# A change to a kernel

A Trainium2 kernel in raw Bass. Each change is traced through the code before it is run; then its result is given, and at the end why.

## The inputs

From the reference program:

~~~python
D_MODEL = 1024
BATCH = 1
SEQ = 256
DEPTH = 2
DN_HEADS = 8
DN_DK = 128
DN_DV = 128
DN_CONV = 4
DN_CHUNK = 64
SB_HEADS = 8
SB_DH = 64
SB_BLOCK = 128
D_FF = 3584
N_EXPERTS = 8
TOP_K = 2
MOE_BLOCK = 128
EPS = 1e-6
N_DENSE = (DEPTH + 1) // 2
N_MOE = DEPTH // 2
N_BRANCH = 2
DN_QK = DN_HEADS * DN_DK
DN_V = DN_HEADS * DN_DV
SB_W = SB_HEADS * SB_DH
_WIDTHS = (2 * DN_QK + DN_V, DN_V, DN_HEADS, DN_HEADS, SB_W, SB_W, SB_W, N_BRANCH * D_MODEL)
IN_COLS = sum(_WIDTHS)
SPLIT_AT = tuple(int(s) for s in np.cumsum(_WIDTHS)[:-1])
N_A_LAYERS = DEPTH // 2
N_B_LAYERS = DEPTH - N_A_LAYERS
D_FF_2 = 2816
RMS_EPS = 1e-6
S5_GROUP_CH = 16
S5_GROUPS = D_MODEL // S5_GROUP_CH
S5_STATE = 64
DT_MIN = 0.001
DT_MAX = 0.1
N_HEADS = 16
HEAD_DIM = D_MODEL // N_HEADS
N_KV_HEADS = 4
Q_PER_KV = N_HEADS // N_KV_HEADS
CMP_LEN = 32
CMP_STRIDE = 16
CMP_HIDDEN = 2 * HEAD_DIM
SEL_LEN = 64
SEL_TOPN = 8
WIN = 512
WIN_QB = 128
SEL_QB = 64
N_BRANCH_2 = 3
ATTN_SCALE = HEAD_DIM ** -0.5
def setup_inputs(seed=0):
    out = dict(first_inputs(seed))
    for name, value in second_inputs(seed + 1).items():
        if name != "x":
            out[name + "_2"] = value
    return out
def setup_inputs(seed=0):
    import zlib
    import numpy as np
    out = dict(_drawn_inputs(seed))
    spreads = {}
    factors = {'dn_out_norm': 4.417,
     'router_b': 4.964,
     'ffn1_norm_2': 4.886,
     'mix_norm_2': 6.028,
     'ffn2_norm_2': 5.365,
     's5_a_re_2': 64.0,
     's5_a_im_2': 2.705,
     's5_log_dt_2': 2.775,
     's5_b_re_2': 3.764,
     's5_b_im_2': 3.806,
     's5_c_re_2': 3.769,
     's5_c_im_2': 3.762,
     'kv_norm_2': 8.0,
     'k_norm_cmp_2': 36.566,
     'k_norm_slc_2': 8.0,
     'k_norm_win_2': 8.0,
     'cmp_pos_k_2': 8.0,
     'q_norm_2': 8.0,
     'cmp_pos_v_2': 8.0}
    for name, (base, spread) in spreads.items():
        noise = np.random.default_rng([zlib.crc32(name.encode()), seed]).standard_normal(out[name].shape)
        drawn = base * np.exp(spread * noise) if base else spread * noise
        out[name] = __import__('jax').numpy.asarray(drawn.astype(out[name].dtype))
    for name, factor in factors.items():
        out[name] = (out[name] * factor).astype(out[name].dtype)
    return out
~~~

## The kernel

This version passes the check below. Parts that the changes do not touch are left out, as marked.

~~~python
from contextlib import ExitStack
import concourse.bass as bass
from concourse import mybir
import numpy as np
F32 = mybir.dt.float32
U32 = mybir.dt.uint32
F32R = mybir.dt.float32r
ALU = mybir.AluOpType
ACT = mybir.ActivationFunctionType
AX = mybir.AxisListType.X
P = 128
TOK = 256
NT = TOK // P
D = 1024
KT = D // P
# ... lines 16 to 20 left out
BLK1 = FF1 // 256
BLK2 = FF2 // 256
# ... lines 23 to 28 left out
RING = 6
UNIT = 2048
TWO_PI = 2 * np.pi
def columns(spec):
    at, out = 0, {}
# ... lines 34 to 48 left out
FIRST = 8
UN = columns([("ada0", FIRST), ("w_in0", 30), ("up0", 6), ("w_out0", 4), ("ffn", 3 * BLK1),
              ("w_in1", 30), ("up1", 6), ("w_out1", 4), ("moe", 3 * BLK1 * EXPERTS),
              ("ffn1_0", 3 * BLK2), ("glu", 4), ("ffn2_0", 3 * BLK2), ("kv", 6), ("ffn1_1", 3 * BLK2),
              ("q", 4), ("w_o", 4), ("ffn2_1", 3 * BLK2)])
# ... lines 54 to 60 stand in the diff
FINAL_NORM = 4
def program(nc, A):
    ctx = ExitStack()
    with ctx:
        def sb(name, cols, dt=F32):
            return ctx.enter_context(nc.sbuf_tensor(name, [P, cols], dt))
        sems = {}
        def sem(name):
            if name not in sems:
                sems[name] = ctx.enter_context(nc.semaphore(name))
            return sems[name]
        ATTENTION = dict(attn_vector=("bias_tab", "cmp_src", "kv_sq", "hid_t", "kv_copied", "kc_sq", "kv_ms", "kc_ms", "kv_read",
# ... lines 73 to 80 left out
        def mixer(name, l):
            for group, names in MIXER.items():
                if name in names:
                    return sem(group), l * len(names) + names.index(name) + 1
        def at(name, count, stage=0, total=None):
            return sem(name), stage * (TOTAL[name] if total is None else total) + count
        with ExitStack() as plain:
            ring = [plain.enter_context(nc.sbuf_tensor(f"ring{r}", [P, UNIT], F32)) for r in range(RING)]
        ring_low = [sb(f"ring_low{r}", UNIT, F32R) for r in range(RING)]
# ... lines 90 to 92 left out
        WORK = 28160
        HB, FSB, FGB = WORK, WORK + 2048, WORK + 3072
        with nc.sbuf_tensor("before_gathered", [P, 8192], F32), nc.sbuf_tensor("gathered", [P, 8192], F32) as GATHERED:
            pass
        with nc.sbuf_tensor("big", [P, WORK], F32) as BIG, nc.sbuf_tensor("tail", [P, 4096], F32) as TAIL:
            pass
        PARTS = sb("parts", WORK, F32R)
        TAIL_PARTS = sb("tail_parts", 4096, F32R)
        H = TAIL[:, 0:KT * TOK]
# ... lines 102 to 111 left out
        PS = ctx.enter_context(nc.psum_tensor("banks", [P, 8 * 512], F32))
        bank = [PS[:, b * 512:(b + 1) * 512] for b in range(8)]
# ... lines 114 to 127 left out
        PROJ, CONV, SC = 0, 15360, 21504
        Z_, SBQ, SBK, SBV, GATES = 24 * TOK, 32 * TOK, 36 * TOK, 40 * TOK, 44 * TOK
        SLOT = dict(A=0, B=2048, C=4096, D=SC, E=SC + 2048, F=SC + 4096)
        SQ0 = HB
        EG, WT, ST = FSB, FGB, HB
        LTS, UBUF = HB, SLOT["D"]
        OD, OSB = SLOT["E"], SLOT["F"]
        ZB, VT = CONV + 2048, HB + 1024
        SP = (FSB, CONV + 5120, SBQ, SBQ + 768)
# ... lines 137 to 149 left out
        QB, OB, LG, PT, CPT = 0, 2048, 4096, 10240, HB
# ... lines 151 to 161 left out
        def big(off, width, p0=0, pn=P):
            if off >= WORK:
                return TAIL[p0:p0 + pn, off - WORK:off - WORK + width]
            return BIG[p0:p0 + pn, off:off + width]
        def parts(off, width):
# ... lines 167 to 177 stand in the diff
        NORM_BANK = (7, 7, 0, 7, 7, 7, 0, 4, 0, None, 0, 7)
        ROOM2 = dict(ffn1_0=ROOM_S5, ffn2_0=ROOM_GLU, ffn1_1=ROOM_KV)
# ... lines 180 to 190 stand in the diff
        def turned(area, b):
            return parts(area + b % 2 * 512 + TOK, TOK)
        MOE = UN["moe"]
        XHL = ((22528, 23552), (26624, WORK))
        XSLOT = (XW, XW + UNIT, XW + 2 * UNIT, SEL)
# ... lines 196 to 203 left out
        def loop_rounds(blocks):
            return (blocks - 3) // 2
        tab_dram = A["tab"]
        MIX_UNITS = 12
        WEIGH_OPS = 9
# ... lines 209 to 233 left out
        def _(sp):
# ... lines 235 to 242 left out
            for n in range(RING, 2 * RING):
                sp.wait_ge(sem("unit_done"), n - RING + 1)
# ... lines 245 to 250 left out
            with sp.Fori(2, whole) as m:
                for r in range(RING):
                    sp.wait_ge(sem("unit_done"), m * RING + (r + 1 - RING))
                    sp.dma_start(ring[r][:, :], A["wall"][m * RING + (r + LATER)]).then_inc(sem(f"loaded{r}"), 16)
            for n in range(whole * RING, MOE):
                sp.wait_ge(sem("unit_done"), n - RING + 1)
                sp.dma_start(ring[n % RING][:, :], A["wall"][n + LATER]).then_inc(sem(f"loaded{n % RING}"), 16)
            def pair_half(q, i, unit, k_half):
                r = (MOE + q) % RING
                sp.wait_ge(sem("unit_done"), i * 84 + (MOE + q - RING + 1))
# ... lines 261 to 263 left out
            def expert_units(i, e):
                for b in range(BLK1):
# ... lines 266 to 274 left out
                    sp.wait_ge(sem("unit_done"), i * 84 + (MOE + q + 2 - RING + 1))
# ... lines 276 to 284 left out
            first = -(-rest // RING)
            for n in range(rest, first * RING):
                sp.wait_ge(sem("unit_done"), n - RING + 1)
                sp.dma_start(ring[n % RING][:, :], A["wall"][n + LATER]).then_inc(sem(f"loaded{n % RING}"), 16)
            units = UN["width"]
            whole = units // RING
            with sp.Fori(first, whole) as m:
                for r in range(RING):
                    sp.wait_ge(sem("unit_done"), m * RING + (r + 1 - RING))
                    sp.dma_start(ring[r][:, :], A["wall"][m * RING + (r + LATER)]).then_inc(sem(f"loaded{r}"), 16)
            for n in range(whole * RING, units):
                sp.wait_ge(sem("unit_done"), n - RING + 1)
# ... lines 297 to 302 left out
        def _(pe):
# ... lines 304 to 307 left out
            def cols_unit(n, dst, kt=KT, tiles=2, src=H, rounds=0, width=TOK, src_off=0, normed=None, quarter=None):
                arrived(n, rounds)
                for t in range(tiles):
                    for k in range(kt):
                        if normed is not None and t == 0:
                            pe.wait_ge(*at("normed", k + 1, normed))
                        if quarter is not None and t == 0 and k % 2 == 0:
                            pe.wait_ge(*quarter(k // 2 + 1))
                        mm = pe.matmul(dst(t), tile(n, k * tiles + t),
# ... lines 317 to 324 stand in the diff
                        pe.wait_ge(*at("norm_sq", t // 2 + 1, SUMMED.index(i)))
                    mm = pe.matmul(half(b, 0), ones, big(SQ0 + t * TOK, TOK), start=(t == 0), stop=(t == KT - 1))
                mm.then_inc(sem("norm_sum"), 1)
            def ada():
                for n in range(FIRST):
# ... lines 330 to 337 left out
                    mm.then_inc(sem("unit_done"), 1)
# ... lines 339 to 353 left out
            def ada_later(first, count, o, col):
                pe.wait_ge(sem("ada_weighed"), (first + count) * WEIGH_OPS)
                for n in range(count):
                    for t in range(2):
                        c = col + 2 * n + t
                        mm = pe.matmul(o[:, c:c + 1], ada_sum(first + n)[:, t * P:(t + 1) * P], ones[:, 0:1], start=True, stop=True)
                mm.then_inc(sem("ada_summed"), 1)
            def product(o, high, low, in_high, in_low, start, stop, **kw):
# ... lines 362 to 375 stand in the diff
                    for k in range(KT):
                        beta_gates(l, k)
                with pe.Fori(0, 3) as i:
                    for u in range(RING):
                        pe.wait_ge(sem("evac"), l * 30 + i * RING + u + 1)
                        pe.wait_ge(sem("w_low"), i * RING + (SPLITS[f"w_in{l}"] + u + 1))
                        cols_split(UN[f"w_in{l}"] + u, lambda t: half(u, t), ROOM_MIX, f"w_in{l}" if u == 0 else None)
                for p in range(18, PROJECTIONS):
                    pe.wait_ge(sem("evac"), l * 30 + p + 1)
                    pe.wait_ge(sem("w_low"), SPLITS[f"w_in{l}"] + p + 1)
                    cols_split(UN[f"w_in{l}"] + p, lambda t: half(p % RING, t), ROOM_MIX)
# ... lines 387 to 395 left out
            def qkc(which, h, n):
                return big(CONV + (which * HEADS + h) * TOK + n * P, P)
            def delta(l):
                pe.wait_ge(sem("evac"), l * 30 + 36)
                pe.wait_ge(sem("con_rest"), CON_PARTS * 16)
                pe.wait_ge(*mixer("gu", l))
# ... lines 402 to 406 left out
                pe.wait_ge(*mixer("cum_read", l))
# ... lines 408 to 503 left out
                pe.wait_ge(*mixer("vnew0", l))
# ... lines 505 to 515 left out
                pe.wait_ge(*mixer("state", l))
                pe.wait_ge(*at("z_out", 6, l, 8))
                for h in range(HEADS):
                    o = bank[4 + h // 4][:, (h % 4) * P:(h % 4 + 1) * P]
                    pe.matmul(o, big(SLOT["F"] + (8 + h) * P, P), big(SLOT["D"] + (8 + h) * P, P), start=True, stop=False)
                    mm = pe.matmul(o, big(WT + h * P, P), big(ST + h * P, P), start=False, stop=True)
                mm.then_inc(mixer("vnew_ps1", l)[0], 1)
                pe.wait_ge(*mixer("q_dec", l))
                pe.wait_ge(*mixer("vt_out", l))
                pe.wait_ge(*mixer("vnew1", l))
                for h in range(HEADS):
                    o = bank[h // 2]
                    c = (h % 2) * TOK
                    pe.matmul(o[:, c:c + P], big(SLOT["A"] + h * P, P), big(SLOT["B"] + h * P, P), start=True, stop=True)
                    pe.matmul(o[:, c + P:c + 2 * P], big(ST + h * P, P), qkc(0, h, 1), start=True, stop=False)
                    mm = pe.matmul(o[:, c + P:c + 2 * P], big(SLOT["A"] + (8 + h) * P, P), big(SLOT["B"] + (8 + h) * P, P),
# ... lines 532 to 545 left out
            def stick(l):
                for h in range(HEADS):
                    if h % 2 == 0:
                        pe.wait_ge(*at("stick_p", h // 2 + 1, l, 4))
                    p0 = 64 * (h % 2)
                    o = bank[2 + h // 4][p0:p0 + 64, ((h // 2) % 2) * TOK:((h // 2) % 2 + 1) * TOK]
                    pe.matmul(o, big(VT + h * 64, 64), big(ZB + h * 384, TOK), start=True, stop=False)
                    mm = pe.matmul(bank[2 + h // 4][p0:p0 + 64, ((h // 2) % 2) * TOK + P:((h // 2) % 2 + 1) * TOK],
                                   big(VT + 512 + h * 64, 64), big(ZB + h * 384 + TOK, P), start=False, stop=True)
                mm.then_inc(mixer("stick_ps", l)[0], 1)
# ... lines 556 to 570 stand in the diff
                    for t in range(2):
                        for k in range(k0, k0 + 4):
                            if t == 0 and k % 2 == 0:
                                pe.wait_ge(*at("mixed", k // 2 + 1, l, 4))
                            mm = pe.matmul(half(0, t), tile(n, k * 2 + t), big(SLOT["D"] + k * TOK, TOK), start=(k == 0 and t == 0),
# ... lines 576 to 582 stand in the diff
                    for o in range(KT):
                        mm = pe.matmul(half(4 + o // 2, o % 2), ring[n % RING][:, (f * KT + o) * P:(f * KT + o + 1) * P],
                                       FG[:, par2 * 512 + f * TOK:par2 * 512 + (f + 1) * TOK],
                                       start=(first and f == 0 and o % 2 == 0), stop=True, skip_group_check=True)
                mm.then_inc(sem("unit_done"), 1)
            def slots_up(i, q, k_half, block, xh, xl):
# ... lines 589 to 591 left out
                for kk in range(4):
                    k = 4 * k_half + kk
                    mm = product(bank[block % 2][:, :], parts(xh + k * P, P), parts(xl + k * P, P),
                                 view(PARTS, slot_at(q) + kk * TOK, [[1024, 2], [1, TOK]]),
                                 view(ring_low[r], kk * TOK, [[1024, 2], [1, TOK]]), k == 0, k == KT - 1)
                mm.then_inc(sem("unit_done"), 1)
            def slots_down(i, q, block, b, acc):
# ... lines 599 to 601 left out
                high = parts(slot_at(q), UNIT)
                for f in range(2):
                    for c in range(2):
                        w = slice(f * 1024 + c * 512, f * 1024 + (c + 1) * 512)
                        mm = product(bank[acc + c][:, :], turned(FSB, b)[:, f * P:(f + 1) * P],
                                     turned(FGB, b)[:, f * P:(f + 1) * P], high[:, w], ring_low[r][:, w],
                                     b == 0 and f == 0, True, skip_group_check=True)
                mm.then_inc(sem("unit_done"), 1)
# ... lines 610 to 674 left out
            def dense_up(i, q, block):
# ... lines 676 to 683 left out
                mm.then_inc(sem("unit_done"), 2)
# ... lines 685 to 710 left out
            def ffn_split(name, blocks, base, room):
                n, sp0, b0 = UN[name], SPLITS[name], SPLIT_BLOCKS[name]
                def step(p, i=0):
# ... lines 714 to 719 left out
                    pe.wait_ge(sem("w_low"), i * RING + (sp0 + p + 1))
# ... lines 721 to 724 left out
                    else:
# ... lines 726 to 744 left out
                        mm.then_inc(sem("unit_done"), 1)
# ... lines 746 to 764 left out
            for l in range(LAYERS):
# ... lines 766 to 796 left out
                pe.wait_ge(sem("count"), 1)
# ... lines 798 to 818 left out
            def glu_row(k):
                pe.wait_ge(sem("y_gelu"), k + 1)
                for u in range(2):
# ... lines 822 to 827 left out
                    if k == KT - 1:
                        mm.then_inc(sem("unit_done"), 1)
# ... lines 830 to 1006 left out
        def _(ve):
            def lk(ins):
                link(ve, "vector_step", ins)
            def tt(out, a, b, op):
                return ve.tensor_tensor(out, a, b, op)
            def norm_v(i, scale_off, shift, dst=None, split=None, room=ROOM):
                dst = H if dst is None else dst
                def h_low(c):
                    ve.wait_ge(*at("h_high", c + 1, INPUTS[split]))
                    if split[:4] == "w_in":
                        ve.wait_ge(*at("ba", c + 1, i // 2))
                    tt(parts(HB + c * 512, 512), H[:, c * 512:(c + 1) * 512], parts(h_high(room) + c * 512, 512).bitcast(F32),
                       ALU.subtract).then_inc(sem("h_low"), 1)
# ... lines 1020 to 1032 left out
            def w_low(n, count, room, i=0):
                ve.wait_ge(sem("w_high"), i * RING + count)
                r = n % RING
                tt(ring_low[r][:, :], ring[r][:, :], parts(w_high(room, n), UNIT).bitcast(F32), ALU.subtract)\
                    .then_inc(sem("w_low"), 1)
            def ffn_split_v(name, blocks, base, room, beside=None):
                n, sp0, b0 = UN[name], SPLITS[name], SPLIT_BLOCKS[name]
                def step(p, i=0):
                    which, b = unit_role(p)
                    g = (b % 2) * 512
                    if which == 1:
                        ve.wait_ge(sem("silu"), i * 2 + (base + b + 1))
                        ve.wait_ge(sem("unit_done"), i * RING + (n + p + 1))
# ... lines 1046 to 1065 left out
            def slots_low(i, q):
                ve.wait_ge(sem("x_high"), i * 84 + (q + 1))
                r = (MOE + q) % RING
                tt(ring_low[r][:, :], ring[r][:, :], parts(slot_at(q), UNIT).bitcast(F32), ALU.subtract).then_inc(sem("x_low"), 1)
# ... lines 1070 to 1074 left out
            def slots_gate(i, q, block):
                g = block % 2 * 512
                ve.wait_ge(sem("silu"), i * 28 + (BLK1 + block + 1))
                ve.wait_ge(sem("unit_done"), i * 84 + (MOE + q + 1))
# ... lines 1079 to 1141 left out
            def dense_gate(i, q, block):
                g = block % 2 * 512
                ve.wait_ge(sem("silu"), i * 28 + (BLK1 + block + 1))
                ve.wait_ge(sem("unit_done"), i * 84 + (MOE + q + 1))
                tt(FG[:, g:g + 512], FS[:, g:g + 512], bank[2 * (block % 2) + 1][:, :], ALU.mult).then_inc(sem("gated"), 1)
            def dense_expert_v(i, e):
# ... lines 1148 to 1152 left out
                ve.wait_ge(sem("unit_done"), i * 84 + (MOE + last + 1))
# ... lines 1154 to 1228 left out
            def weigh(u, done, rounds):
                ve.wait_ge(sem(f"loaded{u}"), rounds * 16 + 16 * (done // RING + 1))
                if not (isinstance(rounds, int) and done < 2):
                    ve.wait_ge(sem("unit_done"), rounds * RING + (done - 1))
                for k in range(KT):
# ... lines 1234 to 1237 left out
                    else:
                        ve.wait_ge(sem("weighted"), rounds * (RING * KT) + (done * KT + k - 1))
                        ve.scalar_tensor_tensor(acc, w, ADA_C[:, k:k + 1], acc, ALU.mult, ALU.add).then_inc(sem("weighted"), 1)
            def weigh_later(n):
                s, w, loads = ada_slot(n)
                ve.wait_ge(sem(f"ada_loaded{s}"), 16 * loads)
                done = n * WEIGH_OPS
                acc = (ada_sum(n), big(FSB + TOK, TOK) if n < MIX_UNITS else big(ADA_FFN + 28 * TOK, TOK))
                for k in range(KT):
                    if k < 2:
                        if n and k:
                            ve.wait_ge(sem("ada_weighed"), done)
                        ve.tensor_scalar(acc[k % 2], w[:, k * TOK:(k + 1) * TOK], ADA_C[:, k:k + 1], None, ALU.mult)\
                            .then_inc(sem("ada_weighed"), 1)
                    else:
                        ve.wait_ge(sem("ada_weighed"), done + k - 1)
                        ve.scalar_tensor_tensor(acc[k % 2], w[:, k * TOK:(k + 1) * TOK], ADA_C[:, k:k + 1], acc[k % 2],
                                                ALU.mult, ALU.add).then_inc(sem("ada_weighed"), 1)
                ve.wait_ge(sem("ada_weighed"), done + KT)
# ... lines 1257 to 1264 left out
            def first_norm(name):
                def h_low(c):
                    ve.wait_ge(sem("h_high"), c + 1)
                    ve.wait_ge(sem("ba"), c + 1)
                    tt(parts(HB + c * 512, 512), H[:, c * 512:(c + 1) * 512],
                       parts(h_high(ROOM_MIX) + c * 512, 512).bitcast(F32), ALU.subtract).then_inc(sem("h_low"), 1)
# ... lines 1271 to 1274 left out
                for j in range(4):
                    ve.wait_ge(sem("unit_done"), 2 * j + 2)
# ... lines 1277 to 1293 left out
            def x_ready(b, name, blocks, stage):
                if b < 3:
                    ve.wait_ge(*at("bank_out", b + 1, stage))
                else:
                    ve.wait_ge(sem("unit_done"), UN[name] + 3 * blocks)
            def mod(l, part, t=0, w=8):
                return MOD[:, l * 48 + part * 8 + t:l * 48 + part * 8 + t + w]
            for l in range(LAYERS):
# ... lines 1302 to 1314 left out
                ve.scalar_tensor_tensor(SM[:, 32:48], SM[:, 16:32], -1.0, SM[:, 16:32], ALU.mult, ALU.max).then_inc(mixer("a_abs", l)[0], 1)
# ... lines 1316 to 1340 left out
                for p in range(8, PROJECTIONS):
# ... lines 1342 to 1351 left out
                    elif p < 22:
                        x = (p - 20) * 2048
                        ve.wait_ge(*at("conv_silu", p - 19, l, 3))
                        tt(big(SLOT["A"] + x, 2048), big(CONV + x, 2048), big(CONV + x, 2048), ALU.mult).then_inc(sem("qk_sq"), 1)
                    elif p in (23, 24, 28, 29):
                        tap(2, (23, 24, 28, 29).index(p))
                    else:
                        x = (p - 26) * 2048
                        ve.wait_ge(*at("qk_rs", p - 25, l, 2))
                        tt(big(CONV + x, 2048), big(CONV + x, 2048), big(SLOT["A"] + x, 2048), ALU.mult).then_inc(sem("qk_normed"), 1)
                ve.wait_ge(*at("qk_normed", 2, l, 2))
                ve.wait_ge(sem("con_rest"), CON_PARTS * 16)
                tt(view(BIG, SLOT["A"], [[P, 16], [1, P]]), view(CON, CC["upper"], [[0, 16], [1, P]]),
                   view(SM, 64, [[1, 16], [0, P]]), ALU.mult).then_inc(mixer("gu", l)[0], 1)
# ... lines 1366 to 1374 left out
                ve.tensor_copy(SM[:, 80:112], bank[4][:, 0:32]).then_inc(mixer("cum_read", l)[0], 1)
                ve.wait_ge(*mixer("cum_read", l))
                for b in range(4):
                    x = b * 512
                    ve.wait_ge(*at("gr", b + 1, l, 4))
                    tt(chains(SLOT["B"] + x, 4), view(bank[b], 0, [[P, 4], [1, P]]), view(SM, 80 + 4 * b, [[1, 4], [0, P]]),
                       ALU.subtract).then_inc(sem("gr_read"), 1)
                    ve.wait_ge(*at("gr_read", b + 1, l, 4))
                    ve.scalar_tensor_tensor(chains(SLOT["C"] + x, 4), chains(SLOT["B"] + x, 4), 0.0, each(RS, P, 4),
                                            ALU.max, ALU.add).then_inc(sem("decay_arg"), 1)
                tt(SM[:, 112:128], SM[:, 96:112], SM[:, 80:96], ALU.subtract).then_inc(mixer("kd_arg", l)[0], 1)
# ... lines 1386 to 1389 left out
                        ins = ve.scalar_tensor_tensor(big(SLOT["D"] + c * P, P), bank[4 + b][:, (c % 4) * P:(c % 4 + 1) * P],
                                                      SM[:, c:c + 1], big(SLOT["C"] + c * P, P), ALU.mult, ALU.mult)
# ... lines 1392 to 1398 left out
                for s in range(6):
                    for q in range(4):
                        ve.wait_ge(*at("level_p", 4 * s + q + 1, l, 24))
                        inverse = big(SLOT["E" if s < 5 else "F"] + q * 512, 512)
                        tt(inverse, inverse, bank[6 + q % 2][:, :], ALU.subtract).then_inc(sem("level_t"), 1)
                    if s == 0:
                        ve.scalar_tensor_tensor(chains(SLOT["B"], 16), chains(SLOT["B"], 16), 0.0, each(RS, 0, 16),
                                                ALU.min, ALU.add).then_inc(mixer("u_arg", l)[0], 1)
# ... lines 1407 to 1409 left out
                    elif s == 2:
# ... lines 1411 to 1413 left out
                        tt(qv, qv, view(BIG, EG, [[P, 8], [1, P]]), ALU.mult).then_inc(mixer("q_dec", l)[0], 1)
# ... lines 1415 to 1426 left out
                for i, (which, b) in enumerate(((2, 0), (2, 1), (1, 0), (1, 1), (1, 2), (1, 3), (2, 2), (2, 3))):
                    ve.wait_ge(*at("kvt", i + 1, l, 8))
                    scale = 4 * b if which == 2 else (128 if b < 2 else 144) + 4 * b
                    tt(chains(SLOT["C" if which == 1 else "D"] + b * 512, 4), view(bank[4 * (which - 1) + b], 0, [[P, 4], [1, P]]),
# ... lines 1431 to 1433 left out
                ve.tensor_copy(big(SLOT["A"] + 512, 512), bank[1][:, :]).then_inc(mixer("vnew0", l)[0], 1)
# ... lines 1435 to 1438 left out
                ve.tensor_copy(big(ST + 512, 512), bank[1][:, :]).then_inc(mixer("state", l)[0], 1)
# ... lines 1440 to 1443 left out
                ve.tensor_copy(big(VT + 512, 512), bank[3][:, :]).then_inc(mixer("vt_out", l)[0], 1)
# ... lines 1445 to 1447 left out
                ve.tensor_copy(big(SLOT["A"] + 1536, 512), bank[5][:, :]).then_inc(mixer("vnew1", l)[0], 1)
# ... lines 1449 to 1454 left out
                def delta_out(b):
# ... lines 1456 to 1458 left out
                    ve.scalar_tensor_tensor(big(OD + b * 512, 512), e, par("dn_out_norm", 1, l), big(Z_ + b * 512, 512),
                                            ALU.mult, ALU.mult).then_inc(sem("od"), 1)
# ... lines 1461 to 1463 left out
                stick_arg(2)
                delta_out(1)
                stick_arg(3)
                delta_out(2)
# ... lines 1468 to 1488 stand in the diff
                    if t % 2:
                        ins.then_inc(sem("x_new"), 1)
                lk(ve.scalar_tensor_tensor(NSC[:, :], mod(l, 4), 1.0, par("norm_ffn", 8, l * 8), ALU.add, ALU.mult))
                norm_v(norms, None, True, split="ffn" if l == 0 else None)
                norms += 1
                if l == 0:
                    ffn_split_v("ffn", BLK1, 0, ROOM, weigh_beside)
                    mod_later(2, bank[1][:, 0:24], 40, 24)
                    for t in range(KT):
                        x_ready(t // 2, "ffn", BLK1, 0)
# ... lines 1499 to 1508 left out
                tt(view(SM, 48, [[1, 2]]), view(SM, 17, [[8, 2]]), view(SM, 16, [[8, 2]]), ALU.subtract).then_inc(sem("route_arg"), 1)
# ... lines 1510 to 1513 left out
                for first, o in enumerate((FIRST_IS, SECOND_IS)):
                    for n in range(NT):
                        ins = ve.tensor_scalar(SM[:, o + 8 * n:o + 8 * n + 8], con("iota", 8),
                                               SM[:, 32 + first + 8 * n:33 + first + 8 * n], None, ALU.is_equal)
# ... lines 1518 to 1529 left out
                ve.tensor_copy(SMU[:, 24:25], SM[:, COUNT:COUNT + 1]).then_inc(sem("count"), 1)
# ... lines 1531 to 1548 left out
                ve.wait_ge(sem("count"), 1)
# ... lines 1550 to 1557 left out
            def ffn2(name, l, last=False):
                nonlocal norms, done_blocks
                which = name[:4] + "_norm"
                room = ROOM2.get(name, ROOM)
# ... lines 1562 to 1599 left out
            def s5_matrices(p):
# ... lines 1601 to 1608 left out
                def src(i):
# ... lines 1610 to 1612 left out
                def dst(off):
# ... lines 1614 to 1688 left out
            def kv_copy(u):
                ve.wait_ge(sem("unit_done"), UN["kv"] + u + 1)
# ... lines 1691 to 1789 left out
            for u in range(4):
                ve.wait_ge(sem("unit_done"), UN["q"] + u + 1)
# ... lines 1792 to 1809 left out
            lk(tt(c3, c3, view(SM, 0, [[1, 32], [0, NCMP]]), ALU.subtract))
# ... lines 1811 to 1831 left out
            for b in range(4):
                ve.wait_ge(sem("unit_done"), UN["w_o"] + b + 1)
                tt(X[:, b * 512:(b + 1) * 512], X[:, b * 512:(b + 1) * 512], bank[b][:, :], ALU.add).then_inc(sem("x_new"), 1)
            ffn2("ffn2_1", 1, last=True)
        @stage.scalar
        def _(se):
# ... lines 1838 to 1846 stand in the diff
                def step(p, i=0):
                    which, b = unit_role(p)
                    g = (b % 2) * 512
                    if p + 2 < 3 * blocks:
                        w_hi(n + p + 2, room, i)
                    if which == 0:
                        se.wait_ge(sem("unit_done"), i * RING + (n + p + 1))
# ... lines 1854 to 1856 left out
                    if which == 1:
                        se.wait_ge(sem("gated"), i * 2 + (base + b + 1))
                        act(parts(FSB + g, 512), FG[:, g:g + 512], ACT.Copy).then_inc(sem("g_high"), 1)
                for p in range(5):
                    step(p)
                    if p == 4 and name == "ffn1_1":
                        kv_rest()
                with se.Fori(0, loop_rounds(blocks)) as i:
                    for p in range(5, 11):
                        step(p, i)
                for p in range(5 + 6 * loop_rounds(blocks), 3 * blocks - 1):
                    step(p)
            def norm_s(i, shift=None, split=None, room=ROOM):
                if split is not None and i:
                    w_hi(UN[split], room)
# ... lines 1872 to 1879 left out
                if split is not None and i:
                    w_hi(UN[split] + 1, room)
                if i in SUMMED:
                    se.wait_ge(*at("norm_sum", 1, SUMMED.index(i)))
                    lk(act(LNB[:, :], bank[NORM_BANK[i]][:, 0:TOK], ACT.Ln, bias=EPSB[:, 0:1], scale=1 / D))
                    act(RS[:, :], LNB[:, :], ACT.Exp, scale=-0.5).then_inc(sem("norm_rs"), 1)
                for t in range(KT):
# ... lines 1887 to 1893 left out
                    if split is not None and t % 2:
                        c = t // 2
                        se.wait_ge(*at("normed", t + 1, i))
                        act(parts(h_high(room) + c * 512, 512), H[:, c * 512:(c + 1) * 512], ACT.Copy).then_inc(sem("h_high"), 1)
# ... lines 1898 to 1902 left out
            def slots_high(i, q):
                r = (MOE + q) % RING
                se.wait_ge(sem(f"loaded{r}"), i * (14 * 16) + 16 * ((MOE + q) // RING + 1))
                if q >= 4:
                    se.wait_ge(sem("unit_done"), i * 84 + (MOE + q - 3))
                act(parts(slot_at(q), UNIT), ring[r][:, :], ACT.Copy).then_inc(sem("x_high"), 1)
# ... lines 1909 to 1911 left out
            def expert_silu(i, q, block, width):
                g = block % 2 * 512
                se.wait_ge(sem("unit_done"), i * 84 + (MOE + q + 1))
                se.wait_ge(sem("gated"), i * 28 + (BLK1 + block - 1))
                src = bank[block % 2][:, 0:TOK] if width == TOK else bank[2 * (block % 2)][:, :]
                act(FS[:, g:g + width], src, ACT.Silu).then_inc(sem("silu"), 1)
            def slots_expert_s(i, e):
                units = 3 * BLK1 * EXPERTS
                for b in range(BLK1):
# ... lines 1921 to 1927 left out
                    act(turned(FSB, b), bank[6 + b % 2][:, 0:TOK], ACT.Copy).then_inc(sem("x_turned_high"), 1)
# ... lines 1929 to 1936 left out
                se.wait_ge(sem("unit_done"), i * 84 + (MOE + last + 1))
# ... lines 1938 to 1983 left out
            for l in range(LAYERS):
# ... lines 1985 to 1987 left out
                def evacuate(p, dst):
# ... lines 1989 to 1991 left out
                    se.wait_ge(sem("unit_done"), i * RING + (UN[name] + u + 1))
                    act(dst, bank[u % RING][:, :], ACT.Copy).then_inc(sem("evac"), 1)
# ... lines 1994 to 2002 left out
                se.wait_ge(*mixer("a_abs", l))
# ... lines 2004 to 2010 left out
                for p in range(12, PROJECTIONS):
# ... lines 2012 to 2029 left out
                    if p == 24:
                        se.wait_ge(*at("qk_log", 8, l, 8))
                        act(big(SLOT["B"], 2048), big(SLOT["B"], 2048), ACT.Exp, scale=-0.5).then_inc(sem("qk_rs"), 1)
                for b in range(4):
                    se.wait_ge(*at("decay_arg", b + 1, l, 4))
                    act(big(SLOT["C"] + b * 512, 512), big(SLOT["C"] + b * 512, 512), ACT.Exp, scale=-1.0).then_inc(sem("decay_l"), 1)
# ... lines 2036 to 2038 left out
                se.wait_ge(*mixer("kd_arg", l))
# ... lines 2040 to 2042 left out
                for b in range(4):
                    se.wait_ge(*at("kk", 5 + b, l, 8))
                    act(big(SLOT["A"] + b * 512, 512), bank[b][:, :], ACT.Copy).then_inc(sem("qk_out"), 1)
                for b in range(4):
                    se.wait_ge(*at("lt", b + 1, l, 4))
                    act(big(SLOT["C"] + b * 512, 512), bank[4 + b][:, :], ACT.Copy).then_inc(sem("lt_out"), 1)
                for s in range(6):
                    for q in range(4):
                        se.wait_ge(*at("level_u", 4 * s + q + 1, l, 24))
                        act(big(UBUF + q * 512, 512), bank[q][:, :], ACT.Copy).then_inc(sem("level_uc"), 1)
                        se.wait_ge(*at("level_turned", 4 * s + q + 1, l, 24))
                        act(big(SLOT["F"] + q * 512, 512), bank[4 + q % 2][:, :], ACT.Copy).then_inc(sem("level_f"), 1)
                    if s == 1:
                        se.wait_ge(*mixer("u_arg", l))
                        act(big(SLOT["B"], 2048), big(SLOT["B"], 2048), ACT.Exp).then_inc(mixer("u_exp", l)[0], 1)
# ... lines 2058 to 2072 left out
                act(big(WT, 512), bank[2][:, :], ACT.Copy, scale=-1.0)
                act(big(WT + 512, 512), bank[3][:, :], ACT.Copy, scale=-1.0).then_inc(mixer("w_neg", l)[0], 1)
# ... lines 2075 to 2083 left out
                for b in range(4):
                    se.wait_ge(*at("o_sum", b + 1, l, 4))
                    act(big(SLOT["E"] + b * 512, 512), bank[4 + b][:, :], ACT.Ln, bias=EPSB[:, 0:1], scale=1 / P).then_inc(sem("o_log"), 1)
                    se.wait_ge(*at("o_log", b + 1, l, 4))
                    act(big(SLOT["E"] + b * 512, 512), big(SLOT["E"] + b * 512, 512), ACT.Exp, scale=-0.5).then_inc(sem("o_rs"), 1)
# ... lines 2089 to 2094 stand in the diff
                    ffn_split_s("ffn", BLK1, 0, ROOM)
                    continue
                for b in range(4):
                    se.wait_ge(sem("hn_ps"), b + 1)
                    if b == 1:
                        se.wait_ge(sem("route_arg"), 1)
                        act(SM[:, 48:50], SM[:, 48:50], ACT.Exp).then_inc(sem("route_exp"), 1)
                    act(parts(HN_HIGH + b * 512, 512), bank[4 + b][:, :], ACT.Copy).then_inc(sem("hn_high"), 1)
                se.wait_ge(sem("count"), 1)
# ... lines 2104 to 2111 left out
            def ffn2(name):
                nonlocal norms, done_blocks
                room = ROOM2.get(name, ROOM)
                norm_s(norms, split=name, room=room)
                norms += 1
                ffn_split_s(name, BLK2, done_blocks, room)
                done_blocks += BLK2
            ffn2("ffn1_0")
# ... lines 2120 to 2125 left out
            for k in range(KT):
                if k:
                    se.wait_ge(sem("scanned"), k)
                act(view(SM, MAG + 1, [[TOK, 4], [1, TOK - 1]]), view(SM, 192 + 4 * k, [[1, 4], [0, TOK - 1]]), ACT.Copy)\
# ... lines 2130 to 2132 left out
                act(big(D_DIAG + k % 4 * P, P), ident, ACT.Copy, scale=par("s5_d", 1, k)).then_inc(sem("s5_scalar"), 1)
# ... lines 2134 to 2136 left out
            for u in range(4):
                se.wait_ge(sem("unit_done"), UN["glu"] + u + 1)
                act(big(SLOT["D"] + u * 512, 512), bank[(6, 7, 0, 1)[u]][:, :], ACT.Sigmoid).then_inc(sem("glu_sig"), 1)
# ... lines 2140 to 2203 left out
        def _(po):
# ... lines 2205 to 2211 left out
            for n in range(MIX_UNITS):
                if n < 2:
                    po.wait_ge(sem("unit_done"), FIRST)
# ... lines 2215 to 2224 left out
                        po.tensor_tensor(view(BIG, LTS + q * 512, [[P, 4], [1, P]]), view(BIG, SLOT["C"] + q * 512, [[P, 4], [1, P]]),
                                         view(CON, CC["level"] + (s + 1) * P, [[0, 4], [1, P]]), ALU.mult).then_inc(sem("level_mask"), 1)
# ... lines 2227 to 2249 left out
def laid_out(inputs):
    a = {k: np.asarray(v) for k, v in inputs.items()}
    def cols(w, kt=KT, tiles=2):
# ... lines 2253 to 2264 left out
    at = 0
# ... lines 2266 to 2338 left out
    def first(w):
# ... lines 2340 to 2393 left out
~~~

## The check

Each version is built for the chip and then run in the instruction-level simulator with its race detector on. The run must end, and the outputs must be finite and agree with the reference within bounds. A version can fail by a data race, a semaphore race, a deadlock, NaN or inf, wrong values, a read of memory that it has not written, or a refusal by the build. The simulator fills memory that was never written with NaN and refuses most reads of bytes that still belong to an earlier tile.

## Change 1, to the kernel above

~~~diff
--- before.py
+++ after.py
@@ -54,7 +54,7 @@
 NUNITS = UN["width"] + LATER
 TOTAL = dict(norm_sq=4, norm_sum=1, norm_rs=1, normed=8, x_new=4, ba=4, h_low=4, h_high=4, bank_out=3)
 SUMMED = (0, 1, 2, 3, 4, 5, 6, 7, 8, 10, 11)
-MIXER = dict(mixer_v=("a_abs", "gu", "cum_read", "kd_arg", "u_arg", "q_dec", "vnew0", "state", "vt_out", "vnew1", "stick_out"),
+MIXER = dict(mixer_v=("a_abs", "gu", "cum_read", "kd_arg", "u_arg", "q_dec", "vnew0", "state", "vt_out", "vnew1", ),
              mixer_s=("beta_exp", "a_ln", "decay_exp", "u_exp", "w_neg"),
              mixer_p=("cum", "vnew_ps", "w_ps", "state_ps", "vt_ps", "vnew_ps1", "stick_ps"))
 UPDATED = (1, 2, 3, 4, 6, 7, 8, 10, 11)
@@ -167,11 +167,14 @@
             if off >= WORK:
                 return TAIL_PARTS[:, off - WORK:off - WORK + width]
             return PARTS[:, off:off + width]
+        def half(b, t):
+            return bank[b][:, t * TOK:(t + 1) * TOK]
         def w_high(room, n):
             return room[n % 2]
         def h_high(room):
             return room[2]
         ROOM = ROOM_MIX = (SLOT["E"], SLOT["D"], SLOT["F"])
+        ROOM_UP, ROOM_OUT, SUM_LOW, OSB_HIGH = (0, CONV, SLOT["C"]), (0, CONV + 2048, SLOT["C"]), SLOT["B"], OSB + 1024
         ROOM_GLU = (11264, 13312, 23552)
         ROOM_S5 = (S5P, BBT, 26112)
         ROOM_KV = (3072, 5120, 7168)
@@ -180,11 +183,13 @@
         PROJECTIONS = 30
         SPLITS, SPLIT_BLOCKS = {}, {}
         splits = blocks_before = 0
-        for name, count in (("w_in0", 0), ("ffn", BLK1), ("w_in1", 0), ("ffn1_0", BLK2), ("ffn2_0", BLK2), ("ffn1_1", BLK2),
-                            ("ffn2_1", BLK2)):
+        for name, count, blocks in (("w_in0", PROJECTIONS, 0), ("od0", 5, 0), ("osb0", 0, 0), ("mixed0", 3, 0), ("ffn", 3 * BLK1, BLK1),
+                                    ("w_in1", PROJECTIONS, 0), ("od1", 5, 0), ("osb1", 0, 0), ("mixed1", 3, 0),
+                                    ("ffn1_0", 3 * BLK2, BLK2), ("ffn2_0", 3 * BLK2, BLK2), ("ffn1_1", 3 * BLK2, BLK2),
+                                    ("ffn2_1", 3 * BLK2, BLK2)):
             SPLITS[name], SPLIT_BLOCKS[name] = splits, blocks_before
-            splits += 3 * count if count else PROJECTIONS
-            blocks_before += count
+            splits += count
+            blocks_before += blocks
         INPUTS = {name: i for i, name in enumerate(SPLITS)}
         def unit_role(p):
             return (p % 2, p // 2) if p < 4 else (2, 0) if p == 4 else ((p - 5) % 3, 2 + (p - 5) // 3)
@@ -317,8 +322,6 @@
                                        src[:, src_off + k * width:src_off + (k + 1) * width],
                                        start=(k == 0), stop=(k == kt - 1))
                 mm.then_inc(sem("unit_done"), 1)
-            def half(b, t):
-                return bank[b][:, t * TOK:(t + 1) * TOK]
             def norm(i, b):
                 for t in range(KT):
                     if t % 2 == 0:
@@ -362,14 +365,14 @@
                 pe.matmul(o, high, in_high, start=start, stop=False, **kw)
                 pe.matmul(o, high, in_low, start=False, stop=False, **kw)
                 return pe.matmul(o, low, in_high, start=False, stop=stop, **kw)
-            def cols_split(n, dst, room, first=None):
+            def cols_split(n, dst, room, first=None, low=HB):
                 for t in range(2):
                     for k in range(KT):
                         if first is not None and t == 0 and k % 2 == 0:
                             pe.wait_ge(*at("h_low", k // 2 + 1, INPUTS[first]))
                         c = (k * 2 + t) * P
                         mm = product(dst(t), parts(w_high(room, n) + c, P), ring_low[n % RING][:, c:c + P],
-                                     parts(h_high(room) + k * TOK, TOK), parts(HB + k * TOK, TOK), k == 0, k == KT - 1)
+                                     parts(h_high(room) + k * TOK, TOK), parts(low + k * TOK, TOK), k == 0, k == KT - 1)
                 mm.then_inc(sem("unit_done"), 1)
             def project(l):
                 if l:
@@ -556,15 +559,22 @@
             def combine(l):
                 n = UN[f"up{l}"]
                 pe.wait_ge(*at("stick_arg", 2, l, 8))
-                for u in range(4):
-                    if u == 1:
-                        stick(l)
+                cols_unit(n, lambda t: half(0, t), src=BIG, src_off=OD, quarter=lambda b: at("od", b, l, 4))
+                stick(l)
+                for u in range(1, 4):
                     if u == 2:
-                        pe.wait_ge(*mixer("stick_out", l))
-                    cols_unit(n + u, lambda t: half(u, t), src=BIG, src_off=OD,
-                              quarter=None if u else lambda b: at("od", b, l, 4))
+                        pe.wait_ge(*at("h_low", 4, INPUTS[f"osb{l}"]))
+                    pe.wait_ge(sem("w_low"), SPLITS[f"od{l}"] + u)
+                    cols_split(n + u, lambda t: half(u, t), ROOM_UP, f"od{l}" if u == 1 else None, SUM_LOW)
                 for u in range(2):
-                    cols_unit(n + 4 + u, lambda t: half(4 + 2 * u + t // 2, t % 2), kt=4, tiles=4, src=BIG, src_off=OSB)
+                    pe.wait_ge(sem("w_low"), SPLITS[f"od{l}"] + 4 + u)
+                    for t in range(4):
+                        for k in range(4):
+                            c = (k * 4 + t) * P
+                            mm = product(half(4 + 2 * u + t // 2, t % 2), parts(w_high(ROOM_UP, n + 4 + u) + c, P),
+                                         ring_low[(n + 4 + u) % RING][:, c:c + P], parts(OSB_HIGH + k * TOK, TOK),
+                                         parts(OSB + k * TOK, TOK), k == 0, k == 3)
+                    mm.then_inc(sem("unit_done"), 1)
                 n = UN[f"w_out{l}"]
                 arrived(n)
                 for k0 in (0, 4):
@@ -576,7 +586,8 @@
                                            stop=(k == KT - 1), skip_group_check=True)
                 mm.then_inc(sem("unit_done"), 1)
                 for u in range(1, 4):
-                    cols_unit(n + u, lambda t: half(u, t), src=BIG, src_off=SLOT["D"])
+                    pe.wait_ge(sem("w_low"), SPLITS[f"mixed{l}"] + u)
+                    cols_split(n + u, lambda t: half(u, t), ROOM_OUT, f"mixed{l}" if u == 1 else None, SUM_LOW)
             def down(n, par2, first=False, rounds=0):
                 arrived(n, rounds)
                 for f in range(2):
@@ -1468,21 +1479,35 @@
                 delta_out(3)
                 for h in range(4, HEADS):
                     stick_arg(h)
-                ve.wait_ge(*mixer("stick_ps", l))
-                ve.tensor_copy(big(OSB, 512), bank[2][:, :])
-                ve.tensor_copy(big(OSB + 512, 512), bank[3][:, :]).then_inc(mixer("stick_out", l)[0], 1)
+                def sum_low(name, source):
+                    for b in range(4):
+                        ve.wait_ge(*at("h_high", b + 1, INPUTS[name]))
+                        tt(parts(SUM_LOW + b * 512, 512), big(source + b * 512, 512),
+                           parts(h_high(ROOM_UP) + b * 512, 512).bitcast(F32), ALU.subtract).then_inc(sem("h_low"), 1)
                 n = UN[f"up{l}"]
+                sum_low(f"od{l}", OD)
+                w_low(n + 1, SPLITS[f"od{l}"] + 1, ROOM_UP)
+                for c in range(4):
+                    ve.wait_ge(*at("h_high", c // 2 * 2 + 2, INPUTS[f"osb{l}"]))
+                    tt(parts(OSB + c * TOK, TOK), half(2 + c // 2, c % 2), parts(OSB_HIGH + c * TOK, TOK).bitcast(F32), ALU.subtract)                        .then_inc(sem("h_low"), 1)
+                w_low(n + 2, SPLITS[f"od{l}"] + 2, ROOM_UP)
                 for b in range(4):
                     ve.wait_ge(sem("unit_done"), n + b + 1)
                     tt(big(SLOT["D"] + b * 512, 512), bank[b][:, :], big(GATES + b * 512, 512), ALU.mult)
+                    if b:
+                        w_low(n + 2 + b, SPLITS[f"od{l}"] + 2 + b, ROOM_UP)
+                w_low(n + 7, SPLITS[f"mixed{l}"] + 1, ROOM_OUT)
                 for b in range(4):
                     if b % 2 == 0:
                         ve.wait_ge(sem("unit_done"), n + 5 + b // 2)
                     lk(tt(big(SLOT["E"] + b * 512, 512), bank[4 + b][:, :], big(GATES + 2048 + b * 512, 512), ALU.mult))
                     tt(big(SLOT["D"] + b * 512, 512), big(SLOT["D"] + b * 512, 512), big(SLOT["E"] + b * 512, 512), ALU.add)\
                         .then_inc(sem("mixed"), 1)
+                sum_low(f"mixed{l}", SLOT["D"])
                 n = UN[f"w_out{l}"]
                 for t in range(KT):
+                    if t in (0, 2):
+                        w_low(n + 2 + t // 2, SPLITS[f"mixed{l}"] + 2 + t // 2, ROOM_OUT)
                     ve.wait_ge(sem("unit_done"), n + t // 2 + 1)
                     ins = ve.scalar_tensor_tensor(X[:, t * TOK:(t + 1) * TOK], bank[t // 2][:, (t % 2) * TOK:(t % 2 + 1) * TOK],
                                                   mod(l, 2, t, 1), X[:, t * TOK:(t + 1) * TOK], ALU.mult, ALU.add)
@@ -1838,9 +1863,9 @@
             act = se.activation
             def lk(ins):
                 link(se, "scalar_step", ins)
-            def w_hi(n, room, i=0):
+            def w_hi(n, room, i=0, done=1):
                 se.wait_ge(sem(f"loaded{n % RING}"), i * 16 + 16 * (n // RING + 1))
-                se.wait_ge(sem("unit_done"), i * RING + (n - 1))
+                se.wait_ge(sem("unit_done"), i * RING + (n - done))
                 act(parts(w_high(room, n), UNIT), ring[n % RING][:, :], ACT.Copy).then_inc(sem("w_high"), 1)
             def ffn_split_s(name, blocks, base, room):
                 n, b0 = UN[name], SPLIT_BLOCKS[name]
@@ -2089,6 +2114,25 @@
                 for j in range(4):
                     se.wait_ge(*at("stick_arg", 2 * j + 2, l, 8))
                     act(big(ZB + j * 768, 768), big(ZB + j * 768, 768), ACT.Exp).then_inc(sem("stick_p"), 1)
+                def sum_high(b, source):
+                    act(parts(h_high(ROOM_UP) + b * 512, 512), big(source + b * 512, 512), ACT.Copy).then_inc(sem("h_high"), 1)
+                n = UN[f"up{l}"]
+                for b in range(4):
+                    se.wait_ge(*at("od", b + 1, l, 4))
+                    sum_high(b, OD)
+                w_hi(n + 1, ROOM_UP)
+                w_hi(n + 2, ROOM_UP)
+                se.wait_ge(*mixer("stick_ps", l))
+                for c in range(4):
+                    act(parts(OSB_HIGH + c * TOK, TOK), half(2 + c // 2, c % 2), ACT.Copy).then_inc(sem("h_high"), 1)
+                for u in range(3, 6):
+                    w_hi(n + u, ROOM_UP)
+                w_hi(n + 7, ROOM_OUT, done=2)
+                for b in range(4):
+                    se.wait_ge(*at("mixed", b + 1, l, 4))
+                    sum_high(b, SLOT["D"])
+                w_hi(n + 8, ROOM_OUT)
+                w_hi(n + 9, ROOM_OUT)
                 norm_s(norms, (l, 3), split="ffn" if l == 0 else None)
                 norms += 1
                 if l == 0:
~~~

### Trace

1. The hunks in order.
- `MIXER`: `stick_out` leaves `mixer_v`, which drops from 11 names to 10.
- `half` moves outward. New areas: `ROOM_UP` = (0, 15360, 4096), `ROOM_OUT` = (0, 17408, 4096), `SUM_LOW` = 2048, `OSB_HIGH` = `OSB`+1024, with `OSB` = SLOT F = 25600, `OD` = SLOT E = 23552 and SLOT D = 21504.
- `SPLITS`: new entries od (5), osb (0) and mixed (3) per layer. `INPUTS` is renumbered.
- `cols_split` gains `low`.
- PE `combine`: units n+1..n+5 and w_out units 1..3 become split products on banks 1..7, waiting on `w_low` and `h_low`.
- VectorE: the `OSB` copies go. `sum_low`, four `OSB` subtractions that read banks 2 and 3, and eight `w_low` calls arrive.
- ScalarE: `w_hi` gains `done`. `sum_high`, four `OSB_HIGH` copies that read banks 2 and 3, and eight `w_hi` calls arrive.

2. Counts. Per layer, `w_high` and `w_low` each gain 8 (n+1..n+5, n+7..n+9), which matches 5+0+3. `SPLITS`: w_in0 0, od0 30, osb0 35, mixed0 35, ffn 38. `h_high` and `h_low` each gain 4+4+4. `INPUTS` gives w_in0 0, od0 1, osb0 2, mixed0 3, ffn 4, and `TOTAL` is 4 per stage, so od0 owns counts 5..8, osb0 9..12 and mixed0 13..16. Both engines issue in that order. `mixer` derives its index from `len(names)`, and the removed name was last, so the other ten keep their offsets.

3. Unit numbers at layer 0: n = `UN["up0"]` = 8+30 = 38, and w_out0 = 44. `unit_done` ≥ m+1 means unit m is finished. `w_hi(39)` waits on `unit_done` ≥ 38 and writes `room[1]` = 15360..17408. `w_hi(40)` waits on ≥ 39 and writes 0..2048. `w_hi(41)` waits on ≥ 40, so unit 39, the last reader of `room[1]`, is done. `w_hi(45, done=2)` waits on ≥ 43 and writes 17408..19456, disjoint from 15360..17408, which unit 43 still reads. `w_hi(46)` waits on ≥ 45, past unit 42, the last reader of `room[0]`. `w_hi(47)` waits on ≥ 46, past unit 45. The rotation of the rooms holds.

4. Can the waits form a cycle? Unit 38 needs its load, `stick_arg` and `od`; VectorE posts the last two before the new block. `stick` needs `stick_p`, posted before the new ScalarE block. Unit 39 needs `w_low` ≥ 31 and `h_low` 5..8, which come from `sum_high(OD)` and `w_hi(39)`. Unit 40 needs `h_low` ≥ 12, which follows `stick_ps`. VectorE trip b=1 waits on `unit_done` ≥ 40, then `w_low(41)` needs `w_high` ≥ 33, which needs `unit_done` ≥ 40. Trip b=3 waits on ≥ 42, then `w_low(43)` needs `w_hi(43)`, which needs ≥ 42. `w_low(45, 36)` needs `unit_done` ≥ 43, and unit 42 needs only `w_low` ≥ 34. Unit 44 needs `mixed`, posted after. Unit 46 needs `w_low` ≥ 37, which needs `unit_done` ≥ 45. Unit 47 needs `w_low` ≥ 38, issued at t=2 after `unit_done` ≥ 45. Every wait is met in turn, so no deadlock arises.

5. The OSB block on ScalarE: after `se.wait_ge(*mixer("stick_ps", l))`, `act(parts(OSB_HIGH + c * TOK, TOK), half(2 + c // 2, c % 2), ...)` runs c=0,1 on bank 2 and c=2,3 on bank 3, with `h_high` reaching 9, 10, 11 and 12. On VectorE the wait is `c // 2 * 2 + 2`: c=0,1 wait for 10 and read bank 2, c=2,3 wait for 12 and read bank 3. Do two engines meet on a bank? The Trainium skill, PSUM — Partial Sum Buffer, states that even two reads of one bank and quadrant from different engines collide. VectorE reads bank 2 only once both bank-2 copies have completed, while ScalarE is on bank 3. VectorE reads bank 3 only after count 12. The rounded wait closes this.

6. PE against those readers. Unit 39 writes bank 1, which `stick` does not use. Unit 40 writes bank 2 after `h_low` ≥ 12, when all four subtractions are done, and unit 41 follows it. Units 42 and 43 read `OSB` and `OSB_HIGH` after the same wait. Bank 1's last earlier reader is `stick_arg(1)` on VectorE, whose definition is left out; it is issued before the `od` increments, and unit 38's `od` ≥ 4 wait precedes unit 39.

7. Overwrites of live SBUF. `w_hi(39)` covers 15360..17408, the q part of CONV, whose last printed reader is PE in `delta`, before the `o_sum` waits ScalarE has passed. `ZB` = 17408..20480 stays intact until `w_hi(45)`, and its reader `stick` precedes unit 42 on PE. SLOT C, used for the high halves, was last read ahead of the same `o_sum` chain. `SUM_LOW` overwrites SLOT B, read by PE in `delta`; VectorE has since waited on `o_rs` or later through `delta_out`, whose waits are left out. `SP` regions at SBQ = 8192 and 20480 are disjoint from all new areas. Other contents of SLOT F at this point are in left-out lines; the bytes 25600..26624 were the old copy's target, and 26624..27648 are new.

8. Second use of SLOT C, SLOT B and SLOT E. `sum_high(b, SLOT["D"])` waits on `mixed` ≥ b+1, and VectorE posts that after `unit_done` ≥ 43, past unit 41, the last PE reader of SLOT C. VectorE's own read of SLOT C finished with `h_low` ≥ 8, which unit 39 waited on. `sum_low(mixed)` rewrites SLOT B after `h_high` ≥ 13, which follows `mixed` and therefore unit 41. The SLOT E writes come after `unit_done` ≥ 43, later than ScalarE's and VectorE's reads of `OD`. Unit 44 and `sum_high` both only read SLOT D.

9. Following `norm_s`: `w_hi(UN["ffn"], ROOM)` with unit 48 waits on `unit_done` ≥ 47 and writes SLOT E, which no w_out unit reads. Unit 49 waits on ≥ 48 and writes SLOT D after unit 44 and after `sum_low(mixed)`, since unit 45 waited on `h_low` ≥ 16. `ring_low[r]` rewrites: `w_low(45)` takes slot 3, last read by unit 39, and its `w_high` wait implies `unit_done` ≥ 43.

10. Values and legality. Unit 42 indexes weights at (k·4+t)·128, matching `tile(n, k * tiles + t)`, with a top of 2048. Each t opens with `start` and closes before the next group opens in the same bank, so the bits cleared by the second `start` belong to a finished group. Each subtraction has one PSUM input or none, and the outputs are float32r through `parts`, the dtype of the other `product` operands. All operands start at partition 0, and the widths are 256 and 512. Nothing new is allocated. Dropping `arrived` is covered by the `loaded` wait in `w_hi`, which reaches PE through `w_low`.

11. Weighing. No fault follows from the printed lines. The riskiest new access is VectorE reading banks 2 and 3 beside ScalarE's copies, closed by `at("h_high", c // 2 * 2 + 2, ...)`, with PE's rewrite held by `at("h_low", 4, INPUTS[f"osb{l}"])`. The remaining exposure is in left-out lines about SLOT F and the hard-coded stage indices. The version is expected to pass.

Verdict before the run: it passes the check (chance of passing: 72 in 100).

### Result

The version passed the check. It also gave the right result on a Trainium2 chip.

## Why change 1 passed

A near version failed with a data race:

~~~text
PsumBankConflict: PSUM bank conflict (core 0): DVE READ(banks) and the earlier Activation READ(banks) both use PSUM bank 2, partitions 0-31, and nothing orders them: the earlier instruction is Activation instruction #202 and engine DVE is only synchronized with Activation instructions through #201.
Prior Instruction I-22538 : ACT Activation out=[dt.float32r@parts_set+26880:[[28160, 128], [1, 256]]] in=[dt.float32@banks_set+1280:[[4096, 128], [1, 256]], 0, 1, 0] func=ActivationFunctionType.Copy  update:S[h_high]++1
[cut]
~~~

From that version to this one:

~~~diff
--- before.py
+++ after.py
@@ -1489,5 +1489,5 @@
                 w_low(n + 1, SPLITS[f"od{l}"] + 1, ROOM_UP)
                 for c in range(4):
-                    ve.wait_ge(*at("h_high", c + 1, INPUTS[f"osb{l}"]))
+                    ve.wait_ge(*at("h_high", c // 2 * 2 + 2, INPUTS[f"osb{l}"]))
                     tt(parts(OSB + c * TOK, TOK), half(2 + c // 2, c % 2), parts(OSB_HIGH + c * TOK, TOK).bitcast(F32), ALU.subtract)                        .then_inc(sem("h_low"), 1)
                 w_low(n + 2, SPLITS[f"od{l}"] + 2, ROOM_UP)
~~~

The tightest spot is the new `OSB` block, where ScalarE and VectorE both read banks 2 and 3. ScalarE copies `half(2 + c // 2, c % 2)` for c = 0..3, so c=0,1 use bank 2, c=2,3 use bank 3, and `h_high` reaches 9, 10, 11, 12 at layer 0. VectorE's wait `at("h_high", c // 2 * 2 + 2, INPUTS[f"osb{l}"])` gives 10, 10, 12, 12: a bank is read only after both of its ScalarE copies have completed.

The rule comes from the Trainium skill, PSUM — Partial Sum Buffer: two engines on one bank and quadrant collide, reads against reads and disjoint columns included. The message agrees.

The near version waits `c + 1`, so VectorE's c=0 read of bank 2 needs only count 9. The message's prior instruction I-22538 reads `banks_set+1280` = 2·512+256 and writes `parts_set+26880` = 26624+256, which is ScalarE's c=1 copy (#202); DVE was synchronized only through #201, likely the c=0 copy. The DVE instruction is cut from the message and is likely the c=0 subtraction. No chip run of the near version is shown; by the skill page such a collision raises an error and can corrupt the reads. PE's rewrite of bank 2 is held by `at("h_low", 4, INPUTS[f"osb{l}"])`.

The trace in hindsight. The forecast was right. Step 5 decided it: its counts 10 and 12 and the read-against-read rule match the near version's message. Step 7 is incomplete, not false, in "`SP` regions at SBQ = 8192 and 20480 are disjoint from all new areas": that pair is, but `SP` has four entries, `FSB` = 30208, CONV+5120 = 20480, 8192 and 8960; the starts lie outside the new areas, and the widths are left out. Steps 6 and 7 rested on left-out lines (`stick_arg`'s definition, `delta_out`'s waits, other contents of SLOT F), and step 10 on the unseen `tile` and `arrived`. Step 10 is false in "the widths are 256 and 512": the new `w_hi` and `w_low` operands are `UNIT` = 2048 wide and the weight slices 128, which changes nothing in the verdict. The pass settles the doubts on SLOT F and the stage indices; the chip run gave the right result.

To carry over. When a change has ScalarE and VectorE read column halves of the same PSUM bank and quadrant, check that the second engine's wait count (or a barrier) covers every access of the first engine to that bank and quadrant that is not itself ordered after the second engine's read, not only the half whose data it needs.
